# A change to a kernel

A Trainium2 kernel in raw Bass. Each change is traced through the code before it is run; then its result is given, and at the end why.

## The inputs

From the reference program:

~~~python
D_MODEL = 1024
BATCH = 1
SEQ = 256
DEPTH = 2
CHUNK = 64
N_LEFT_CHUNKS = 8
BAND = (N_LEFT_CHUNKS + 1) * CHUNK
HEAD_DIM = 64
N_HEADS_A = 8
N_HEADS_B = 8
A_W = N_HEADS_A * HEAD_DIM
B_W = N_HEADS_B * HEAD_DIM
MIX_W = A_W + B_W
REL_CLIP = 256
Q_BLOCK = 128
LRU_WIDTH = D_MODEL
LRU_BLOCKS = 4
LRU_BLOCK_W = LRU_WIDTH // LRU_BLOCKS
CONV_WIDTH = 4
LRU_C = 8.0
D_FF = -(-(8 * D_MODEL) // (3 * 256)) * 256
RMS_EPS = 1e-6
N_ATTN_LAYERS = (DEPTH + 1) // 2
N_REC_LAYERS = DEPTH // 2
N_ATTN_HEADS = D_MODEL // HEAD_DIM
N_DIFF_HEADS = N_ATTN_HEADS // 4
DIL_GROUPS = ((128, 1), (512, 4), (2048, 16))
HEADS_PER_DIL = (N_ATTN_HEADS - N_DIFF_HEADS) // len(DIL_GROUPS)
N_DIL_HEADS = HEADS_PER_DIL * len(DIL_GROUPS)
DIL_WIDTH = N_DIL_HEADS * HEAD_DIM
DIFF_QK_DIM = HEAD_DIM // 2
DIFF_QK_WIDTH = N_DIFF_HEADS * 2 * DIFF_QK_DIM
DIFF_V_WIDTH = N_DIFF_HEADS * HEAD_DIM
ATTN_IN_WIDTH = 3 * DIL_WIDTH + 2 * DIFF_QK_WIDTH + DIFF_V_WIDTH
BLOCK = 128
HGRN_HEADS = 8
def setup_inputs(seed=0):
    out = dict(first_inputs(seed))
    for name, value in second_inputs(seed + 1).items():
        if name != "x":
            out[name + "_2"] = value
    return out
def setup_inputs(seed=0):
    import zlib
    import numpy as np
    out = dict(_drawn_inputs(seed))
    spreads = {}
    factors = {'rg_b_a': 8.0,
     'rg_b_i': 8.0,
     'attn_norm_2': 7.052,
     'dil_q_gain_2': 8.0,
     'dil_k_gain_2': 8.0,
     'diff_q_gain_2': 4.808,
     'diff_k_gain_2': 5.316,
     'diff_lambda_q2_2': 5.207,
     'diff_lambda_k2_2': 3.546,
     'diff_out_gain_2': 5.576,
     'ffn_norm_2': 3.454,
     'hgrn_norm_2': 4.36,
     'hgrn_lb_logits_2': 3.228,
     'hgrn_out_gain_2': 3.561,
     'moe_norm_2': 3.072}
    for name, (base, spread) in spreads.items():
        noise = np.random.default_rng([zlib.crc32(name.encode()), seed]).standard_normal(out[name].shape)
        drawn = base * np.exp(spread * noise) if base else spread * noise
        out[name] = __import__('jax').numpy.asarray(drawn.astype(out[name].dtype))
    for name, factor in factors.items():
        out[name] = (out[name] * factor).astype(out[name].dtype)
    return out
~~~

## The kernel

This version passes the check below. Parts that the changes do not touch are left out, as marked.

~~~python
from contextlib import ExitStack
import concourse.bass as bass
from concourse import mybir
P = 128
D = 1024
SEQ = 256
KT = D // P
TT = SEQ // P
HD = 64
KEYS = P + SEQ
N_HEADS_A = 8
N_HEADS_B = 8
CHUNK = 64
REL_CLIP = 256
D_FF = 2816
CHUNKS_FF = (D_FF + 511) // 512
# ... lines 17 to 25 left out
NE = 8
# ... lines 27 to 31 left out
MASKED = 1e30
NS = 7
# ... lines 34 to 41 left out
AX = mybir.AxisListType
def build(nc, a, out):
    ctx = ExitStack()
    with ctx:
        def sb(name, shape, dt=F32):
            return ctx.enter_context(nc.sbuf_tensor(name, shape, dt))
        def sem(name):
            return ctx.enter_context(nc.semaphore(name))
# ... lines 50 to 57 left out
        ps = ctx.enter_context(nc.psum_tensor("ps", [P, 8, 512], F32))
# ... lines 59 to 66 left out
        XN = page(2).rearrange("p (t d) -> p t d", t=TT)
        HT = page(1).rearrange("p (k t) -> p k t", k=KT)
# ... lines 69 to 72 left out
        gpre = sb("gpre", [P, D])
# ... lines 74 to 76 left out
        ident = sb("ident", [P, P])
        ones128 = sb("ones128", [P, P])
        ones64 = sb("ones64", [P, P])
        ones32 = sb("ones32", [P, P])
        before = sb("before", [P, P])
# ... lines 82 to 84 left out
        dist = sb("dist", [P, 4, KEYS])
# ... lines 86 to 89 left out
        epscol = sb("epscol", [P, 2])
        sumsq = sb("sumsq", [P, 32])
        rstd = sb("rstd", [P, 32])
        neg_max = sb("neg_max", [P, 2, 16])
# ... lines 94 to 96 left out
        wrouter = sb("wrouter", [P, KT, NE])
# ... lines 98 to 131 left out
        landed = [sem(f"landed{s}") for s in range(NS)]
        x_in = [sem(f"x_in{t}") for t in range(TT)]
        rows_in = sem("rows_in")
# ... lines 135 to 140 stand in the diff
        ident_ok = sem("ident_ok")
        dist_ok = sem("dist_ok")
        mask_ok = sem("mask_ok")
        bias_ok = sem("bias_ok")
# ... lines 145 to 159 left out
        s_evac = sem("s_evac")
# ... lines 161 to 233 left out
        E_plan = project(E_w_in, several("F", 2304, 2) + several("H", 2816, 1) + several("F", 0, 6) + several("H", 1536, 3))
# ... lines 235 to 240 left out
        class Steps:
            def __init__(self, eng, s):
                self.eng, self.s, self.n = eng, s, 0
            def link(self, ins):
                self.n += 1
                ins.then_inc(self.s, 1)
                self.eng.wait_ge(self.s, self.n)
# ... lines 248 to 269 left out
        norm_gains = [("norm_mix_pre", 0), ("norm_ffn_pre", 0), ("norm_mix_pre", 1), ("norm_ffn_pre", 1),
# ... lines 271 to 284 left out
        def norm_sums(act, k, t):
            if k:
                act.wait_ge(s_x, 2 * (k - 1) + t + 1)
            else:
                act.wait_ge(x_in[t], 16)
            nc.scalar.activation(unread[:, t, :], X[:, t, :], ACT.Square, scale=float(D) ** -0.5,
                                 accum_out=sumsq[:, 2 * k + t:2 * k + t + 1]).then_inc(s_ss, 1)
# ... lines 292 to 301 left out
        def norm_gpsimd(pool, step, k, t):
            if 1 <= k <= 4:
                m = k - 1
                c = 16 + 4 * m + 2 * t
                pool.wait_ge(s_yss, 4 * m + 2 * t + 2)
                step.link(nc.gpsimd.tensor_scalar(sumsq[:, c:c + 1], sumsq[:, c:c + 1], sumsq[:, c + 1:c + 2], EPS, ALU.add, ALU.add))
                nc.gpsimd.tensor_tensor(rstd[:, 16 + 2 * m + t:17 + 2 * m + t], sumsq[:, c:c + 1], halves[:, 0:1],
                                        ALU.pow).then_inc(s_yrstd, 1)
            c = 2 * k + t
            pool.wait_ge(s_ss, c + 1)
            step.link(nc.gpsimd.tensor_scalar(sumsq[:, c:c + 1], sumsq[:, c:c + 1], EPS, None, ALU.add))
            nc.gpsimd.tensor_tensor(rstd[:, c:c + 1], sumsq[:, c:c + 1], halves[:, 0:1], ALU.pow).then_inc(s_rstd, 1)
        has_post = lambda k: 1 <= k <= 4
        def post_gain(dve, k, t):
# ... lines 316 to 318 left out
            for h in (1, 0):
# ... lines 320 to 322 left out
                nc.vector.tensor_tensor(XN[:, t, d], Y[:, t, d], gpost[:, d], ALU.mult).then_inc(s_yg, 1)
        def residual(dve, k, t):
            m = k - 1
            if has_post(k):
# ... lines 327 to 329 left out
                nc.vector.scalar_tensor_tensor(X[:, t, :], XN[:, t, :], rstd[:, c:c + 1], X[:, t, :],
                                               ALU.mult, ALU.add).then_inc(s_x, 1)
            else:
                dve.wait_ge(*y_done(m, t))
# ... lines 334 to 340 stand in the diff
                nc.vector.scalar_tensor_tensor(XN[:, t, d], X[:, t, d], rstd[:, c:c + 1], gpre[:, d],
                                               ALU.mult, ALU.mult).then_inc(s_xn, 1)
        def norm_low(dve, k, t):
# ... lines 344 to 346 left out
                return
            for h in range(2):
# ... lines 349 to 354 stand in the diff
                for kt in range(4):
                    mm = nc.tensor.transpose(ps[:, 4 + 2 * t + h, kt * P:(kt + 1) * P],
                                             XN[:, t, (4 * h + kt) * P:(4 * h + kt + 1) * P], ident[:, :])
# ... lines 358 to 405 left out
        def by_columns(pe, u, bank, fs=(0, 1), ts=(0, 1)):
# ... lines 407 to 423 left out
        def by_tokens(pe, u, bank, ts=(0, 1)):
# ... lines 425 to 454 left out
        def unit_tensor(pe, plan, j, banks, part=None):
# ... lines 456 to 462 left out
            bank = ps[:, banks[j], :]
# ... lines 464 to 497 left out
        def ffn_tensor(pe, n):
# ... lines 499 to 527 left out
            def turn(c, t, bank):
                pe.wait_ge(s_v, count_ff(n, c, t))
                for f in range(width_ff(c) // P):
                    mm = nc.tensor.transpose(ps[:, bank + t, f * P:(f + 1) * P], whole[:, t, f * P:(f + 1) * P], ident[:, :])
                mm.then_inc(s_ft, 1)
# ... lines 533 to 589 left out
        def ffn_scalar(act, n):
# ... lines 591 to 597 left out
            def high(c, t):
# ... lines 599 to 602 left out
                bank = ps[:, (0 if c == CHUNKS_FF - 1 else 2) + t, 0:w]
# ... lines 604 to 618 left out
        def ffn_vector(dve, n):
# ... lines 620 to 627 left out
            def low(c, t):
                dve.wait_ge(s_hh, count_ff(n, c, t))
                w = width_ff(c)
                bank = ps[:, (0 if c == CHUNKS_FF - 1 else 2) + t, 0:w]
# ... lines 632 to 653 left out
        def setup_gpsimd(pool, step):
            nc.gpsimd.iota(disti[:, 0:P], [[-1, P]], base=0, channel_multiplier=1)
            nc.gpsimd.iota(disti[:, P:], [[-1, SEQ]], base=P, channel_multiplier=1)
            nc.gpsimd.iota(distm[:, :], [[1, 3 * CAP]], base=0, channel_multiplier=0)
            nc.gpsimd.memset(ones128[:, :], 1.0)
            nc.gpsimd.memset(stickmask[:, :], 0.0)
            nc.gpsimd.memset(causal[:, :, :], 1.0)
            nc.gpsimd.memset(restart[:, :], 1.0)
            step.link(nc.gpsimd.memset(scores_T[:, :, :, :], 0.0))
            nc.gpsimd.tensor_copy(iota_j[:, :], distm[:, :]).then_inc(const_ok, 1)
            pool.wait_ge(const_ok, 1)
            for q in range(2):
                step.link(nc.gpsimd.affine_select(out=causal[64 * q:64 * q + 64], in_=causal[64 * q:64 * q + 64],
                                                  compare_op=ALU.is_ge, fill=0.0, base=0, pattern=[[0, 2], [1, CHUNK]],
                                                  channel_multiplier=-1))
            nc.gpsimd.memset(restart[:, :].rearrange("p (c t) -> p c t", t=CHUNK)[:, :, 0:1], 0.0)
            nc.gpsimd.affine_select(out=before[:, :], in_=ones128[:, :], compare_op=ALU.is_gt, fill=0.0, base=0,
                                    pattern=[[1, P]], channel_multiplier=-1)
            keys_select(stickmask, ALU.is_gt, 0, 1, -MASKED).then_inc(mask_ok, 1)
# ... lines 673 to 727 left out
        def params_last(dve, step):
# ... lines 729 to 736 left out
            nc.vector.tensor_scalar(neg_lam, neg_lam, -LAM_INIT, None, ALU.add).then_inc(params_ok, 1)
# ... lines 738 to 741 left out
        def setup_ln(act):
            act.wait_ge(exp_par, 2)
            nc.scalar.activation(e24, e24, ACT.Ln, bias=1.0).then_inc(exp_par, 1)
        QK = page(3, 2).rearrange("p (f t) -> p f t", t=SEQ)
# ... lines 746 to 750 left out
        A_bias = page(8, 2)[:, 0:8 * KEYS].rearrange("p (h k) -> p h k", h=8)
# ... lines 752 to 755 left out
        A_banks = (0, 1, 2, 3) + (0, 1) * 4
        A_head = lambda n: n + 8 if n < 8 else n - 8
# ... lines 758 to 763 stand in the diff
            def scores(m):
                pair_ = (2 * m, 2 * m + 1)
                pe.wait_ge(s_evac, (2, 2, 4, 4, 8, 8, 10, 10)[m])
# ... lines 767 to 777 left out
            def turn(m):
                for n in (2 * m, 2 * m + 1):
                    if n < 8:
                        pe.wait_ge(a_w, n // 4 + 1)
                    else:
                        pe.wait_ge(a_pn, n // 4 - 1)
                    if n >= 2:
                        pe.wait_ge(a_pt, n - 1)
                    if n == 8:
                        pe.wait_ge(s_evac, 12)
                    for c in range(3):
                        mm = nc.tensor.transpose(ps[:, A_turn_bank(n), c * P:(c + 1) * P],
                                                 A_sc[n // 4][:, n % 4, c * P:(c + 1) * P], ident[:, :])
                    mm.then_inc(a_t, 1)
            def values(m):
                pe.wait_ge(a_pt, 2 * m + 2)
                if m >= 2:
                    pe.wait_ge(a_ot, m - 1)
                if m == 4:
                    pe.wait_ge(s_evac, 12)
                for t in range(TT):
                    for n in (2 * m, 2 * m + 1):
                        g = A_head(n)
                        o = ps[HD * (n % 2):HD * (n % 2) + HD, 2 + m % 2, :]
                        mm = nc.tensor.matmul(o[:, t * P:SEQ], V[:, t, g * HD:(g + 1) * HD],
                                              A_pt[:, n % 2, t * SEQ:SEQ + t * P], start=(t == 0), stop=(t == 1))
                        if t:
                            mm.then_inc(a_pv, 1)
# ... lines 806 to 843 left out
        def A_scalar(act, step):
# ... lines 845 to 867 left out
            def exps(b):
                act.wait_ge(a_mx, b - 1)
                c0 = 4 * (b - 2)
                for i in range(4):
                    for t, c in enumerate((slice(0, P), slice(P, KEYS))):
                        ins = nc.scalar.activation(A_sc[b][:, i, c], A_sc[b][:, i, c], ACT.Exp,
                                                   bias=neg_max[:, t, c0 + i:c0 + i + 1],
                                                   accum_out=sums[:, t, c0 + i:c0 + i + 1])
                ins.then_inc(a_e, 1)
            def turned(n):
# ... lines 878 to 880 left out
                nc.scalar.activation(A_pt[:, n % 2, :], ps[:, A_turn_bank(n), 0:KEYS], ACT.Copy).then_inc(a_pt, 1)
# ... lines 882 to 906 left out
                turned(2 * m), turned(2 * m + 1)
            highs_to(act, A_out[3][0] + 1)
# ... lines 909 to 916 stand in the diff
                for n in ns:
                    dve.wait_ge(a_s, n + 1)
                    nc.vector.tensor_tensor(A_sc[n // 4][:, n % 4, :], ps[:, 4 + n % 2, 0:KEYS], stickmask[:, :],
                                            ALU.add).then_inc(a_sc, 1)
            def biased(*ns):
                for n in ns:
# ... lines 923 to 926 left out
                    nc.vector.tensor_tensor(sc[:, n % 4, P:KEYS], ps[:, 4 + n % 2, P:KEYS], A_bias[:, g, P:KEYS][:, ::-1],
                                            ALU.add).then_inc(a_sc, 1)
# ... lines 929 to 933 left out
            def softplus(b):
                dve.wait_ge(a_ln, b + 1)
                nc.vector.scalar_tensor_tensor(A_na, A_sc[b], 0.0, A_na, ALU.max, ALU.add).then_inc(a_sp, 1)
# ... lines 937 to 943 left out
            def log_weights(b):
                dve.wait_ge(a_cum, b + 1)
                nc.vector.tensor_tensor(A_sc[b], A_sc[b], A_na, ALU.subtract).then_inc(a_d, 1)
            def maxima(b):
# ... lines 948 to 950 left out
                nc.vector.tensor_reduce(neg_max[:, 1, c], A_sc[b][:, :, P:KEYS], AX.X, ALU.max, negate=True).then_inc(a_mx, 1)
# ... lines 952 to 967 left out
            stick_sums(0)
            stick_scores(6)
# ... lines 970 to 975 stand in the diff
            biased(9)
            stick_sums(1)
# ... lines 978 to 1042 left out
        def R_scalar(act, step):
            norm_scalar(act, 2)
            for j in range(4):
                act.wait_ge(*used(R_plan[j][1]))
                for f in range(2):
                    ins = nc.scalar.activation(R_xc[:, 2 * j + f, :], ps[:, j, f * SEQ:(f + 1) * SEQ], ACT.Identity,
                                               bias=column("conv_b", 2 * j + f),
                                               scale=column("conv_w", TAPS * KT + 2 * j + f))
                ins.then_inc(r_x, 1)
            for h in range(2):
                for j in range(4 * h, 4 * h + 4):
                    act.wait_ge(*gates_done(j))
                    bank = ps[:, 4 + j % 4, :]
# ... lines 1056 to 1070 left out
        def R_vector(dve, step):
            norm_vector(dve, 2)
            for u in range(4):
                dve.wait_ge(r_x, u + 1)
                for k in (2, 1, 0):
                    late = TAPS - k
                    for f in range(2):
                        v = R_xc[:, 2 * u + f, late:]
                        ins = nc.vector.scalar_tensor_tensor(v, ps[:, u, f * SEQ:(f + 1) * SEQ - late],
# ... lines 1080 to 1101 left out
            for n in range(4):
                dve.wait_ge(r_h, n + 1)
                dve.wait_ge(s_evac, R_plan[4 + n][2] + 1)
# ... lines 1105 to 1107 left out
        E_sc = [page(i)[:, c:c + 3 * KEYS].rearrange("p (n k) -> p n k", n=3) for i, c in ((7, 0), (8, 0), (2, 0), (9, 2 * KEYS))]
        E_pt = page(9)[:, 0:2 * KEYS].rearrange("p (n k) -> p n k", n=2)
        E_sq = page(10).rearrange("p (n k) -> p n k", k=512)
        E_rs = page(11).rearrange("p (n k) -> p n k", k=512)
        e_sq, e_nn, e_rt, e_inv, e_qn, e_s, e_sc, e_mx, e_e, e_r, e_pn, e_t, e_pt, e_pv, e_ot = (
            sem("e_" + n) for n in ("sq", "nn", "rt", "inv", "qn", "s", "sc", "mx", "e", "r", "pn", "t", "pt", "pv", "ot"))
        E_banks = (0, 1, 2, 3) + (0, 1) * 4
        heads_of = lambda x: [12 + x] if x < 4 else [x - 4, x, x + 4]
# ... lines 1116 to 1127 stand in the diff
            first_tokens(pe, 4, first_units(E_plan, 4))
            pe.wait_ge(const_ok, 2)
            def half(j, part):
# ... lines 1131 to 1136 stand in the diff
                    pe.wait_ge(s_evac, E_plan[2][2] + 1)
                nc.tensor.matmul(ps[:, 2, :], (ones32 if i < 2 else ones64)[:, :], E_sq[:, i % 4, :],
                                 start=True, stop=True).then_inc(e_nn, 1)
            def scores(x):
                pe.wait_ge(e_qn, 2)
                for n in range(2):
                    m = 2 * x + n
                    if m >= 2:
                        pe.wait_ge(e_sc, m - 1)
# ... lines 1146 to 1150 left out
                    nc.tensor.matmul(ps[:, E_score_bank(m), P:KEYS], QK[r, fq, P:SEQ], QK[r, fk, :], start=True, stop=True,
                                     tile_position=(r0, 0)).then_inc(e_s, 1)
            def pair_scores(p):
                x, n = pair_of(p)
# ... lines 1155 to 1167 stand in the diff
            def turned_weights(c, weights):
                if c >= 2:
                    pe.wait_ge(e_pt, c - 1)
                for b in range(3):
                    mm = nc.tensor.transpose(ps[:, 6 + c % 2, b * P:(b + 1) * P], weights[:, b * P:(b + 1) * P], ident[:, :])
                mm.then_inc(e_t, 1)
            def turn(x):
                pe.wait_ge(e_pn, x + 1)
                turned_weights(x, E_sc[x][:, 0, :])
            def pair_turn(p):
                x, n = pair_of(p)
                pe.wait_ge(e_pn, x + 2)
                for i in range(2):
                    turned_weights(pair_head(p) + i, E_sc[x % 4 + i][:, n, :])
            def values(x):
                head = 12 + x
# ... lines 1184 to 1189 stand in the diff
                nc.tensor.matmul(o[:, P:SEQ], V[:, 1, head * HD:(head + 1) * HD], E_pt[:, x % 2, SEQ:KEYS],
                                 start=False, stop=True).then_inc(e_pv, 1)
            def pair_values(p):
                x, n = pair_of(p)
                head = heads_of(x)[n]
                pe.wait_ge(e_pt, pair_head(p) + 2)
                if p == 0:
                    pe.wait_ge(s_evac, E_plan[11][2] + 1)
                    pe.wait_ge(e_rt, 9)
                else:
                    pe.wait_ge(e_ot, 3 + p)
                for t in range(TT):
                    for i in range(2):
                        v = V[:, t, (head + i) * HD:(head + i + 1) * HD]
                        mm = nc.tensor.matmul(ps[HD * i:HD * i + HD, 2 + p % 2, t * P:SEQ], v, E_pt[:, i, t * SEQ:SEQ + t * P],
                                              start=(t == 0), stop=(t == 1))
                        if t:
                            mm.then_inc(e_pv, 1)
# ... lines 1208 to 1211 left out
            half(6, 0), scores(0)
            half(6, 1), scores(1), sum_squares(4)
            half(7, 0), turn(0)
            half(7, 1), values(0), scores(2), sum_squares(5)
            half(8, 0), turn(1)
# ... lines 1217 to 1237 stand in the diff
        def E_scalar(act, step):
            norm_scalar(act, 4)
            def squares(i):
                if i < 8:
                    act.wait_ge(s_evac, E_plan[E_norm_unit[i]][2] + 1)
                else:
                    act.wait_ge(e_ot, 4)
                if i >= 4:
                    act.wait_ge(e_nn, i - 3)
                nc.scalar.activation(E_sq[:, i % 4, :], E_rows(i), ACT.Square).then_inc(e_sq, 1)
            def evac(j):
# ... lines 1249 to 1252 left out
                else:
                    c0 = 768 if j == 2 else 256 * (j - 9)
                    unit_scalar(act, E_plan, j, E_banks, V[:, :, c0:c0 + 256])
            def root(i):
                act.wait_ge(e_nn, i + 1)
                if i >= 4:
                    act.wait_ge(e_qn, i - 3)
                nc.scalar.activation(E_rs[:, i % 4, :], ps[:, 2, :], ACT.Sqrt, bias=epscol[:, 0:1],
                                     scale=1.0 / (HD // 2 if i < 2 else HD)).then_inc(e_rt, 1)
            def exps(x):
                act.wait_ge(e_mx, x + 1)
                sc = E_sc[x % 4]
                for t, c in enumerate(tile_cols):
# ... lines 1266 to 1270 left out
            def turned(c):
# ... lines 1272 to 1274 left out
                nc.scalar.activation(E_pt[:, c % 2, :], ps[:, 6 + c % 2, 0:KEYS], ACT.Copy).then_inc(e_pt, 1)
            def output(x):
                head = 12 + x
                r = slice(HD * (head % 2), HD * (head % 2) + HD)
                act.wait_ge(e_pv, x + 1)
                nc.scalar.activation(OT[r, head // 2, :], ps[r, 3, 0:SEQ], ACT.Copy).then_inc(e_ot, 1)
            def pair_output(p):
                x, n = pair_of(p)
                act.wait_ge(e_pv, pair_head(p) + 2)
                nc.scalar.activation(OT[:, heads_of(x)[n] // 2, :], ps[:, 2 + p % 2, 0:SEQ], ACT.Copy).then_inc(e_ot, 1)
# ... lines 1285 to 1310 left out
            evac(10)
            output(3)
# ... lines 1313 to 1326 stand in the diff
            dve.wait_ge(const_ok, 2)
            def normalise(i):
                dve.wait_ge(e_rt, i + 1)
                nc.vector.reciprocal(E_rs[:, i % 4, :], E_rs[:, i % 4, :]).then_inc(e_inv, 1)
                dve.wait_ge(e_inv, i + 1)
                nc.vector.scalar_tensor_tensor(E_rows(i), E_rows(i), E_gain[i], E_rs[:, i % 4, :], ALU.mult,
                                               ALU.mult).then_inc(e_qn, 1)
            def biased(x):
                sc = E_sc[x]
                for n in range(2):
                    m = 2 * x + n
                    dve.wait_ge(e_s, m + 1)
                    nc.vector.scalar_tensor_tensor(sc[:, n, :], dist[:, 3, :], -slope_of(12 + x), ps[:, E_score_bank(m), 0:KEYS],
                                                   ALU.mult, ALU.add).then_inc(e_sc, 1)
                dve.wait_ge(e_sc, 2 * x + 2)
                k = 2 * x
# ... lines 1343 to 1362 stand in the diff
                k = 2 * x
                if x < 4:
                    step.link(nc.vector.reciprocal(sums[:, :, k:k + 2], sums[:, :, k:k + 2]))
                    step.link(nc.vector.tensor_scalar(sums[:, :, k + 1:k + 2], sums[:, :, k + 1:k + 2], neg_lam, None, ALU.mult))
                    for t, c in enumerate(tile_cols):
                        ins = nc.vector.tensor_scalar(sc[:, 0, c], sc[:, 0, c], sums[:, t, k:k + 1], None, ALU.mult)
                    step.link(ins)
                    for t, c in enumerate(tile_cols):
                        ins = nc.vector.scalar_tensor_tensor(sc[:, 0, c], sc[:, 1, c], sums[:, t, k + 1:k + 2], sc[:, 0, c],
# ... lines 1372 to 1385 left out
            normalise(5)
            normalised(2)
            biased(3)
# ... lines 1389 to 1401 stand in the diff
        G_ls, G_mx, G_ad = (page(i).rearrange("p (u n) -> p u n", u=4) for i in (9, 10, 11))
        G_sq = page(5).rearrange("p (u n) -> p u n", u=4)
# ... lines 1404 to 1419 left out
        def G_tensor(pe):
            first_tokens(pe, 6, first_units(G_plan, 4))
            def half(j, part=None):
                unit_tensor(pe, G_plan, j, G_banks, part)
# ... lines 1424 to 1440 left out
            def states(h):
                pe.wait_ge(g_ks, h + 1)
                if h % 2 == 0:
                    pe.wait_ge(s_evac, G_evac(8 + h // 2))
# ... lines 1445 to 1464 left out
            def sum_squares(u):
                pe.wait_ge(g_sq, u + 1)
                if u == 0:
                    pe.wait_ge(g_at, HG)
                    pe.wait_ge(g_ks, HG)
                    pe.wait_ge(g_st, HG)
                nc.tensor.matmul(ps[:, G_norm_bank[u], :], ones128[:, :], G_sq[:, u, :], start=True, stop=True).then_inc(g_nn, 1)
# ... lines 1472 to 1489 left out
        def G_scalar(act, step):
# ... lines 1491 to 1501 left out
            for u in range(4):
                act.wait_ge(g_kk, u + 1)
                nc.scalar.activation(G_ad[:, u, :], G_ad[:, u, :], ACT.Exp).then_inc(g_ex2, 1)
                for f in (2 * u, 2 * u + 1):
                    nc.scalar.activation(G_k[:, f, :], G_ls[:, u, (f % 2) * SEQ:(f % 2 + 1) * SEQ], ACT.Exp,
                                         bias=ln_1lb[:, f:f + 1])
# ... lines 1508 to 1528 left out
            def keys(h):
# ... lines 1530 to 1567 left out
        def G_vector(dve, step):
# ... lines 1569 to 1606 left out
            def products(h):
# ... lines 1608 to 1613 left out
                for n, (x, y) in enumerate(((G_q, 0), (G_k, 1), (G_q, 3), (G_k, 2))):
                    ins = nc.vector.tensor_tensor(pr[:, n], x[:, h, :], e[:, y], ALU.mult)
# ... lines 1616 to 1627 left out
            def states(h):
# ... lines 1629 to 1633 left out
                nc.vector.scalar_tensor_tensor(st[:, 2], st[:, 1], G_dec[:, h, 2:3], ps[:, 6, 2 * P:3 * P],
                                               ALU.mult, ALU.add).then_inc(g_st, 1)
# ... lines 1636 to 1650 left out
            for u in range(4):
# ... lines 1652 to 1655 left out
                dve.wait_ge(s_evac, G_evac(12 + u))
                nc.vector.tensor_tensor(o, o, pair(G_g, u), ALU.mult).then_inc(g_y, 1)
        LOGIT, OH0, OH1, MASK, GATE, POS, TMP, CUM = (rt[:, n, :].rearrange("p (t e) -> p t e", t=TT) for n in range(8))
# ... lines 1659 to 1662 left out
        XNl = page_r(2).rearrange("p (t d) -> p t d", t=TT)
        XNh = page_r(7).rearrange("p (t d) -> p t d", t=TT)
# ... lines 1665 to 1667 left out
        M_y = page_r(5).rearrange("p (v d) -> p v d", v=2)
        M_sel = page_r(6)[:, 0:TT * CAP].rearrange("p (t j) -> p t j", t=TT)
        M_selT = page_r(6)[:, 256:256 + SEQ]
# ... lines 1671 to 1676 stand in the diff
        m_sel, m_ga, m_xh, m_xl, m_tr, m_st, m_sct, m_sc, m_yh, m_yl = (
            sem("m_" + n) for n in ("sel", "ga", "xh", "xl", "tr", "st", "sct", "sc", "yh", "yl"))
# ... lines 1679 to 1702 left out
        def split_high(act, i, k):
            act.wait_ge(landed[slot_of(k)], 16 * M_per_slot * i + (M_n0[slot_of(k)] + 16 * (k // NS + 1)))
            nc.scalar.activation(unit_parts(k)[0], ring[:, slot_of(k), 0:2048], ACT.Copy).then_inc(m_hi, 1)
        def split_low(dve, i, k):
            dve.wait_ge(m_hi, NU * i + (k + 1))
            high, low = unit_parts(k)
            nc.vector.tensor_tensor(low, ring[:, slot_of(k), 0:2048], high, ALU.subtract).then_inc(m_lo, 1)
# ... lines 1710 to 1713 left out
        def gather(pe, g):
            half, src = g // 2, (XNh, XNl)[g % 2]
# ... lines 1716 to 1721 left out
        def scatter(r, bank):
            for v in range(2):
                mm = nc.tensor.matmul(ps[:, bank, :], M_selT[:, r // 2 * P:(r // 2 + 1) * P],
                                      M_y[:, v, r % 2 * 512:(r % 2 + 1) * 512], start=(v == 0), stop=(v == 1))
            mm.then_inc(m_sct, 1)
        def M_tensor(pe):
# ... lines 1728 to 1739 stand in the diff
            nc.tensor.matmul(ps[:, 5, NE:2 * NE], before[:, :], MASK[:, 1, :], start=False, stop=True)
# ... lines 1741 to 1746 stand in the diff
            pe.wait_ge(m_sel, 1)
            gather(pe, 0)
# ... lines 1749 to 1752 left out
            def turn(i, c):
                pe.wait_ge(m_h, 4 * i + (c // 2 + 1))
                if c:
                    pe.wait_ge(m_ht, 7 * i + c)
                for f in range(4):
                    mm = nc.tensor.transpose(ps[:, 4, f * CAP:(f + 1) * CAP], M_h[:, c % 2, f * P:(f + 1) * P], ident[:, :])
                mm.then_inc(m_tt, 1)
# ... lines 1760 to 1772 left out
            def down_unit(i, k):
                kind, p, q = M_units[k]
                c, half = 2 * p + q // 2, q % 2
# ... lines 1776 to 1786 left out
            with pe.Fori(0, n * NE) as i:
                pe.wait_ge(m_xh, 2 * i + 2)
                pe.wait_ge(m_xl, 2 * i + 2)
                for k in range(NU):
                    if M_units[k][0] == DOWN_U:
                        down_unit(i, k)
                    else:
# ... lines 1794 to 1799 stand in the diff
                            pe.wait_ge(m_yl, i + 1)
                        scatter(r, 7)
                    if k in TURN_AT:
                        turn(i, TURN_AT[k])
# ... lines 1804 to 1815 left out
            pe.wait_ge(m_yl, n * NE + 1)
            pe.wait_ge(m_xl, n * (2 * NE) + 2)
            for r, bank in enumerate((7, 0, 1, 2)):
# ... lines 1819 to 1831 stand in the diff
            n = act.value_load(nblk[0:1, 0:1], min_val=1, max_val=2)
            def tokens_high(half, fills):
                act.wait_ge(m_ga, fills)
                nc.scalar.activation(XTE[:, 0, 4 * half:4 * half + 4].rearrange("p k j -> p (k j)"),
                                     ps[:, GATHER_BANK[2 * half], :], ACT.Copy).then_inc(m_xh, 1)
# ... lines 1837 to 1848 left out
            with act.Fori(0, n * NE) as i:
                for k in range(NU):
# ... lines 1851 to 1859 left out
                    if k == SELT_AT:
                        act.wait_ge(m_tr, i + 1)
                        nc.scalar.activation(M_selT, ps[:, 7, 0:SEQ], ACT.Copy).then_inc(m_st, 1)
# ... lines 1863 to 1867 left out
                nc.scalar.activation(M_y[:, 0, :].rearrange("p (h n) -> p h n", h=2), ps[:, 5:7, :], ACT.Copy).then_inc(m_yh, 1)
        def M_vector(dve, step):
# ... lines 1870 to 1884 stand in the diff
                if k == 1:
                    nc.vector.tensor_tensor(M_w[:, 1], M_top[:, 1], M_top[:, 0], ALU.subtract).then_inc(m_top, 1)
                step.link(nc.vector.tensor_tensor(onehot, src, M_top[:, k].to_broadcast([P, TT, NE]), ALU.is_equal))
                for t in range(TT):
                    ins = nc.vector.tensor_tensor_scan(CUM[:, t, :], onehot[:, t, :], onehot[:, t, :], 0.0, ALU.add, ALU.bypass)
                step.link(ins)
                step.link(nc.vector.scalar_tensor_tensor(onehot, CUM, 1.0, onehot, ALU.is_equal, ALU.mult))
                if k == 0:
# ... lines 1893 to 1901 stand in the diff
            nc.vector.scalar_tensor_tensor(POS, ps[:, 5, 0:2 * NE].rearrange("p (t e) -> p t e", t=TT), 1.0, MASK,
                                           ALU.add, ALU.mult).then_inc(m_route, 1)
            dve.wait_ge(m_route, 1)
            step.link(nc.vector.tensor_scalar(POS, POS, -1.0, None, ALU.add))
# ... lines 1906 to 1912 left out
            def tokens_low(half, fills):
                dve.wait_ge(m_ga, fills)
                nc.vector.tensor_copy(XTE[:, 1, 4 * half:4 * half + 4].rearrange("p k j -> p (k j)"),
                                      ps[:, GATHER_BANK[2 * half + 1], :]).then_inc(m_xl, 1)
# ... lines 1917 to 1927 left out
            def scattered(r, bank, e, done):
                x = X[:, r // 2, r % 2 * 512:(r % 2 + 1) * 512]
                nc.vector.scalar_tensor_tensor(x, ps[:, bank, :], GATE[:, r // 2, bass.ds(e, 1)], x,
                                               ALU.mult, ALU.add).then_inc(done, 1)
            def result(done):
                nc.vector.tensor_tensor(M_y[:, 1, :].rearrange("p (h n) -> p h n", h=2), ps[:, 5:7, :],
                                        M_y[:, 0, :].rearrange("p (h n) -> p h n", h=2), ALU.subtract).then_inc(done, 1)
            select(0, 0)
            dve.wait_ge(m_ex, 1)
            step.link(nc.vector.tensor_scalar(M_w[:, 0], M_w[:, 1], 1.0, None, ALU.add))
            step.link(nc.vector.reciprocal(M_w[:, 0], M_w[:, 0]))
            step.link(nc.vector.tensor_tensor(M_w[:, 1], M_w[:, 1], M_w[:, 0], ALU.mult))
            for k, onehot in enumerate((OH0, OH1)):
# ... lines 1941 to 1950 stand in the diff
            with dve.Fori(0, n * NE) as i:
                for k in range(NU):
                    if k + AHEAD < NU:
                        split_low(dve, i, k + AHEAD)
# ... lines 1955 to 1974 left out
            for r, bank in enumerate((7, 0, 1, 2)):
                dve.wait_ge(m_sct, n * (4 * NE) + (r + 1))
                x = X[:, r // 2, r % 2 * 512:(r % 2 + 1) * 512]
                nc.vector.scalar_tensor_tensor(x, ps[:, bank, :], GATE[:, r // 2, NE - 1:NE], x,
                                               ALU.mult, ALU.add).then_inc(m_out, 1)
        @block.sync
        def _(sp):
            x_rows = a["x"][0].rearrange("(t p) d -> p t d", p=P)
            sp.dma_start(X[:, 0, :], x_rows[:, 0, :]).then_inc(x_in[0], 16)
            for u, (shape, src) in enumerate(weights):
# ... lines 1985 to 1988 left out
                sp.dma_start(shape(slot_raw(u)), src).then_inc(landed[u % NS_EARLY], 16)
            def expert_load(e, k):
# ... lines 1991 to 2002 left out
                sp.dma_start(dst, src).then_inc(landed[slot_of(k)], 16)
# ... lines 2004 to 2031 left out
        def _(pool):
            step = Steps(pool, pool_step)
# ... lines 2034 to 2046 stand in the diff
                if 1 < k <= 4:
                    pool.wait_ge(s_x, 2 * (k - 1))
                    pool.dma_start(gpost[:, :], row_of(*post_gains[k - 1])).then_inc(gpost_in, 16)
                norm_gpsimd(pool, step, k, 0)
# ... lines 2051 to 2059 stand in the diff
            F_scalar(act, 1)
            E_scalar(act, step)
            F_scalar(act, 2)
# ... lines 2063 to 2065 left out
        def _(dve):
# ... lines 2067 to 2077 left out
        def _(pe):
# ... lines 2079 to 2100 left out
~~~

## The check

Each version is built for the chip and then run in the instruction-level simulator with its race detector on. The run must end, and the outputs must be finite and agree with the reference within bounds. A version can fail by a data race, a semaphore race, a deadlock, NaN or inf, wrong values, a read of memory that it has not written, or a refusal by the build. The simulator fills memory that was never written with NaN and refuses most reads of bytes that still belong to an earlier tile.

## Change 1, to the kernel above

~~~diff
--- before.py
+++ after.py
@@ -135,6 +135,7 @@
         small_in = sem("small_in")
         side_in = sem("side_in")
         gpre_in = sem("gpre_in")
+        gpre_first_in = sem("gpre_first_in")
         gpost_in = sem("gpost_in")
         s_out = sem("s_out")
         const_ok = sem("const_ok")
@@ -334,7 +335,10 @@
                 nc.vector.tensor_tensor(X[:, t, :], X[:, t, :], Y[:, t, :], ALU.add).then_inc(s_x, 1)
         def normalise_tokens(dve, k, t):
             c = 2 * k + t
-            dve.wait_ge(gpre_in, 16 * (k + 1))
+            if k:
+                dve.wait_ge(gpre_in, 16 * k)
+            else:
+                dve.wait_ge(gpre_first_in, 16)
             dve.wait_ge(s_rstd, c + 1)
             for h in range(2):
                 d = slice(512 * h, 512 * h + 512)
@@ -349,6 +353,9 @@
                 dve.wait_ge(s_hth, 4 * k + 2 * t + h + 1)
                 nc.vector.tensor_tensor(HTl[:, t, 4 * h:4 * h + 4, :].rearrange("p k n -> p (k n)"), ps[:, 4 + 2 * t + h, :],
                                         HTh[:, t, 4 * h:4 * h + 4, :].rearrange("p k n -> p (k n)"), ALU.subtract).then_inc(s_htl, 1)
+        def keep_busy(n, bank):
+            for _ in range(n):
+                nc.tensor.matmul(ps[:, bank, 0:P], ident[:, :], ident[:, :], start=True, stop=True)
         def norm_turn(pe, k, t):
             for h in range(2):
                 pe.wait_ge(s_xn, 4 * k + 2 * t + h + 1)
@@ -758,6 +765,7 @@
         A_turn_bank = lambda n: 6 + n % 2 if n < 8 else n % 2
         def A_tensor(pe):
             pe.wait_ge(ident_ok, 1)
+            keep_busy(18, 7)
             norm_turn(pe, 0, 0)
             def half(j, part):
                 unit_tensor(pe, A_plan, j, A_banks, part)
@@ -909,8 +917,6 @@
             output(7)
         def A_vector(dve, step):
             norm_vector(dve, 0)
-            dve.wait_ge(side_in, 16)
-            nc.vector.memset(A_bias[0:CHUNK, :, P:P + CHUNK], -MASKED).then_inc(bias_ok, 1)
             columns_vector(dve, step)
             params_first(dve, step)
             def stick_scores(*ns):
@@ -970,6 +976,8 @@
             log_weights(0)
             stick_scores(7)
             minus_abs(1)
+            dve.wait_ge(side_in, 16)
+            nc.vector.memset(A_bias[0:CHUNK, :, P:P + CHUNK], -MASKED).then_inc(bias_ok, 1)
             dve.wait_ge(bias_ok, 1)
             biased(8)
             softplus(1)
@@ -1116,12 +1124,13 @@
         pair_map = lambda p: 8 + 2 * p
         pair_head = lambda p: 4 + 2 * p
         pair_of = lambda p: (4 + 2 * (p // 3), p % 3)
+        pair_banks = lambda p: (2, 3) if p == 1 else (4, 5)
         E_gain = [gains[:, 1:2], column("diff_k_gain")] + [gains[:, 0:1]] * 3 + [column("dil_k_gain")] * 3 + [gains[:, 2:3]]
         E_row = (12, 14, 0, 2, 4, 6, 8, 10)
         E_norm_unit = (0, 1, 3, 4, 5, 6, 7, 8)
         slope_of = lambda head: 2.0 ** (-8.0 * (head + 1) / (N_DIL + N_DIFF))
         tile_cols = (slice(0, P), slice(P, KEYS))
-        E_score_bank = lambda m: 4 + m % 2 if m < 14 else m % 2
+        E_score_bank = lambda m: 4 + m % 2
         def E_rows(i):
             return (QK[:, E_row[i]:E_row[i] + 2, :] if i < 8 else OT[:, 6:8, :]).rearrange("p f t -> p (f t)")
         def E_tensor(pe):
@@ -1131,6 +1140,8 @@
                 unit_tensor(pe, E_plan, j, E_banks, part)
             def sum_squares(i):
                 pe.wait_ge(e_sq, i + 1)
+                if i == 8:
+                    pe.wait_ge(e_sc, 11)
                 if i:
                     pe.wait_ge(e_rt, i)
                 else:
@@ -1155,13 +1166,15 @@
                 m = pair_map(p)
                 f = heads_of(x)[n] // 2
                 pe.wait_ge(e_qn, 8)
-                if p == 3:
-                    pe.wait_ge(s_evac, E_plan[11][2] + 1)
-                pe.wait_ge(e_sc, m)
+                if p == 1:
+                    pe.wait_ge(e_rt, 8)
+                    pe.wait_ge(e_ot, 3)
+                else:
+                    pe.wait_ge(e_sc, m if p != 2 else m - 2)
                 for c, q, keys in ((slice(0, P), slice(0, P), slice(0, P)), (slice(P, KEYS), slice(P, SEQ), slice(0, SEQ))):
                     for i in range(2):
                         r = slice(HD * i, HD * i + HD)
-                        mm = nc.tensor.matmul(ps[:, E_score_bank(m + i), c], QK[r, f, q], QK[r, 6 + f, keys], start=True,
+                        mm = nc.tensor.matmul(ps[:, pair_banks(p)[i], c], QK[r, f, q], QK[r, 6 + f, keys], start=True,
                                               stop=True, tile_position=(HD * i, 0))
                         if c.start:
                             mm.then_inc(e_s, 1)
@@ -1184,6 +1197,8 @@
                 pe.wait_ge(e_pt, x + 1)
                 if x:
                     pe.wait_ge(e_ot, x)
+                if x == 3:
+                    pe.wait_ge(e_sc, 12)
                 o = ps[HD * (head % 2):HD * (head % 2) + HD, 3, :]
                 nc.tensor.matmul(o[:, 0:SEQ], V[:, 0, head * HD:(head + 1) * HD], E_pt[:, x % 2, 0:SEQ],
                                  start=True, stop=False)
@@ -1217,21 +1232,20 @@
             half(8, 1), values(1), scores(3), sum_squares(6)
             half(9, 0), turn(2), sum_squares(7)
             half(9, 1), values(2)
-            half(10, 0), turn(3), pair_scores(0)
-            half(10, 1), pair_scores(1), values(3)
-            half(11, 0), pair_scores(2), sum_squares(8)
-            half(11, 1)
-            for p in range(3):
+            half(10, 0), turn(3), pair_scores(0), pair_scores(1)
+            half(10, 1), pair_scores(2), values(3)
+            half(11, 0), pair_scores(3), sum_squares(8)
+            half(11, 1), pair_scores(4)
+            pair_turn(0)
+            pair_scores(5)
+            pair_values(0)
+            for p in range(1, 6):
                 pair_turn(p)
-                pair_scores(3 + p)
                 pair_values(p)
             pe.wait_ge(e_qn, 9)
-            pe.wait_ge(e_sc, 14)
+            pe.wait_ge(e_sc, 20)
+            pe.wait_ge(e_ot, 10)
             out_tensor(pe, E_out, 2, OT, 0, 0)
-            for p in range(3, 6):
-                pair_turn(p)
-                pair_values(p)
-            pe.wait_ge(e_ot, 10)
             for n in range(1, 4):
                 out_tensor(pe, E_out, 2, OT, n, 0)
             out_last_tokens(pe, E_out, 2, OT)
@@ -1313,14 +1327,15 @@
             squares(8)
             exps(4)
             exps(5)
-            root(8)
             evac(11)
             for p in range(6):
-                if p == 3:
+                if p == 2:
                     exps(6)
                     exps(7)
                 turned(pair_head(p)), turned(pair_head(p) + 1)
                 pair_output(p)
+                if p == 3:
+                    root(8)
             highs_to(act, E_out[3][0] + 1)
         def E_vector(dve, step):
             norm_vector(dve, 4)
@@ -1343,20 +1358,19 @@
                 for t, c in enumerate(tile_cols):
                     ins = nc.vector.tensor_reduce(neg_max[:, t, k:k + 2], sc[:, 0:2, c], AX.X, ALU.max, negate=True)
                 ins.then_inc(e_mx, 1)
-            def pair_biased(x):
+            def pair_biased(p):
+                x, n = pair_of(p)
                 dve.wait_ge(e_t, x - 2)
-                for n in range(3):
-                    for i in range(2):
-                        head, m = heads_of(x + i)[n], 8 + 6 * (x // 2 - 2) + 2 * n + i
-                        dve.wait_ge(e_s, m + 1)
-                        nc.vector.scalar_tensor_tensor(E_sc[x % 4 + i][:, n, :], dist[:, head // 4, :], -slope_of(head),
-                                                       ps[:, E_score_bank(m), 0:KEYS], ALU.mult, ALU.add).then_inc(e_sc, 1)
-                dve.wait_ge(e_sc, 14 + 6 * (x // 2 - 2))
                 for i in range(2):
-                    k = 2 * (x + i)
-                    for t, c in enumerate(tile_cols):
-                        ins = nc.vector.tensor_reduce(neg_max[:, t, k:k + 1], E_sc[x % 4 + i][:, :, c], AX.XY, ALU.max, negate=True)
-                    ins.then_inc(e_mx, 1)
+                    head, m = heads_of(x + i)[n], pair_map(p) + i
+                    dve.wait_ge(e_s, m + 1)
+                    nc.vector.scalar_tensor_tensor(E_sc[x % 4 + i][:, n, :], dist[:, head // 4, :], -slope_of(head),
+                                                   ps[:, pair_banks(p)[i], 0:KEYS], ALU.mult, ALU.add).then_inc(e_sc, 1)
+            def greatest(x):
+                dve.wait_ge(e_sc, 14 if x < 6 else 20)
+                for t, c in enumerate(tile_cols):
+                    ins = nc.vector.tensor_reduce(neg_max[:, t, 2 * x:2 * x + 1], E_sc[x % 4][:, :, c], AX.XY, ALU.max, negate=True)
+                ins.then_inc(e_mx, 1)
             def normalised(x):
                 sc = E_sc[x % 4]
                 dve.wait_ge(e_e, x + 1)
@@ -1389,13 +1403,20 @@
             normalise(6)
             normalised(3)
             normalise(7)
-            pair_biased(4)
+            for p in range(3):
+                pair_biased(p)
+            greatest(4)
+            greatest(5)
+            pair_biased(3)
             normalised(4)
             normalised(5)
-            normalise(8)
-            pair_biased(6)
+            pair_biased(4)
+            pair_biased(5)
+            greatest(6)
+            greatest(7)
             normalised(6)
             normalised(7)
+            normalise(8)
             lows_to(dve, E_out[3][0] + 1)
         G_q, G_k, G_b, G_g, G_o = (tiles(i) for i in (3, 4, 5, 7, 3))
         G_v = page(6).rearrange("p (t d) -> p t d", t=TT)
@@ -1671,6 +1692,7 @@
         ident_r = page_r(6)[:, 512:512 + P]
         m_lg, m_top, m_ex, m_mask, m_pos, m_route, m_out = (
             sem("m_" + n) for n in ("lg", "top", "ex", "mask", "pos", "route", "out"))
+        m_zero = sem("m_zero")
         m_ht32, m_nh, m_nl = (sem("m_" + n) for n in ("ht32", "nh", "nl"))
         m_hi, m_lo, m_used = (sem("m_" + n) for n in ("hi", "lo", "used"))
         m_sg, m_h, m_tt, m_hh, m_ht = (sem("m_" + n) for n in ("sg", "h", "tt", "hh", "ht"))
@@ -1728,12 +1750,16 @@
             pe.wait_ge(small_in, 16 * 5)
             for t in range(TT):
                 if t:
+                    keep_busy(12, 2)
                     norm_turn(pe, 7, 1)
+                    keep_busy(3, 2)
                 pe.wait_ge(m_ht32, 2 * t + 2)
                 for kt in range(KT):
-                    mm = nc.tensor.matmul(ps[:, 0, t * NE:(t + 1) * NE], HT[:, kt, t * P:(t + 1) * P], wrouter[:, kt, :],
-                                          start=(kt == 0), stop=(kt == KT - 1))
+                    mm = nc.tensor.matmul(ps[:, 0, t * 6 * NE:(t + 1) * 6 * NE].rearrange("p (r e) -> p r e", e=NE),
+                                          HT[:, kt, t * P:(t + 1) * P],
+                                          wrouter[:, kt:kt + 1, :].to_broadcast([P, 6, NE]), start=(kt == 0), stop=(kt == KT - 1))
             mm.then_inc(m_lg, 1)
+            keep_busy(8, 2)
             pe.wait_ge(m_mask, 1)
             nc.tensor.matmul(ps[:, 5, 0:NE], before[:, :], MASK[:, 0, :], start=True, stop=True)
             nc.tensor.matmul(ps[:, 5, NE:2 * NE], ones128[:, :], MASK[:, 0, :], start=True, stop=False)
@@ -1741,6 +1767,7 @@
             for t in range(TT):
                 mm = nc.tensor.matmul(ps[:, 5, 2 * NE:3 * NE], ones128[:, :], MASK[:, t, :], start=(t == 0), stop=(t == TT - 1))
             mm.then_inc(m_pos, 1)
+            keep_busy(8, 2)
             pe.wait_ge(m_route, 1)
             n = pe.value_load(nblk[0:1, 0:1], min_val=1, max_val=2)
             pe.wait_ge(m_nl, 2)
@@ -1794,6 +1821,8 @@
                         columns_unit(i, k)
                     if k in SCATTER_AT:
                         r = SCATTER_AT[k]
+                        if r == 0:
+                            pe.wait_ge(m_zero, 1)
                         if r:
                             pe.wait_ge(m_sc, 4 * i + r)
                         else:
@@ -1819,13 +1848,11 @@
                 scatter(r, bank)
         def M_scalar(act, step):
             split_high(act, 0, 0)
-            norm_sums(act, 7, 0)
-            split_high(act, 0, 1)
-            norm_sums(act, 7, 1)
-            split_high(act, 0, 2)
             for t in range(TT):
+                norm_sums(act, 7, t)
                 act.wait_ge(s_xn, 4 * 7 + 2 * t + 2)
                 nc.scalar.activation(XNh[:, t, :], XN[:, t, :], ACT.Copy).then_inc(m_nh, 1)
+                split_high(act, 0, 1 + t)
             act.wait_ge(m_top, 1)
             nc.scalar.activation(M_w[:, 1], M_w[:, 1], ACT.Exp).then_inc(m_ex, 1)
             act.wait_ge(m_route, 1)
@@ -1870,15 +1897,15 @@
             split_low(dve, 0, 0)
             for t in range(TT):
                 residual(dve, 7, t)
-                if t:
-                    split_low(dve, 0, 1)
                 normalise_tokens(dve, 7, t)
                 for h in range(2):
                     dve.wait_ge(s_tr, 4 * 7 + 2 * t + h + 1)
                     nc.vector.tensor_copy(HT[:, 4 * h:4 * h + 4, t * P:(t + 1) * P],
                                           ps[:, 4 + 2 * t + h, :].rearrange("p (k t) -> p k t", k=4)).then_inc(m_ht32, 1)
+                dve.wait_ge(m_nh, t + 1)
+                nc.vector.tensor_tensor(XNl[:, t, :], XN[:, t, :], XNh[:, t, :], ALU.subtract).then_inc(m_nl, 1)
             dve.wait_ge(m_lg, 1)
-            step.link(nc.vector.tensor_copy(LOGIT, ps[:, 0, 0:TT * NE].rearrange("p (t e) -> p t e", t=TT)))
+            step.link(nc.vector.tensor_copy(LOGIT, ps[:, 0, 0:TT * 6 * NE].rearrange("p (t r) -> p t r", t=TT)[:, :, 0:NE]))
             src = LOGIT
             for k, onehot in enumerate((OH0, OH1)):
                 step.link(nc.vector.tensor_reduce(M_top[:, k], src, AX.X, ALU.max))
@@ -1893,9 +1920,6 @@
                     step.link(nc.vector.scalar_tensor_tensor(TMP, OH0, -MASKED, LOGIT, ALU.mult, ALU.add))
                     src = TMP
             nc.vector.tensor_tensor(MASK, OH0, OH1, ALU.add).then_inc(m_mask, 1)
-            for t in range(TT):
-                dve.wait_ge(m_nh, t + 1)
-                nc.vector.tensor_tensor(XNl[:, t, :], XN[:, t, :], XNh[:, t, :], ALU.subtract).then_inc(m_nl, 1)
             dve.wait_ge(m_pos, 1)
             step.link(nc.vector.tensor_reduce(M_cnt[0:1, 0:1], ps[0:1, 5, 2 * NE:3 * NE], AX.X, ALU.max))
             step.link(nc.vector.tensor_scalar(nblk[0:1, 0:1], M_cnt[0:1, 0:1], float(CAP), 1.0, ALU.is_gt, ALU.add))
@@ -1941,10 +1965,9 @@
                 ins = nc.vector.tensor_tensor(onehot, onehot, M_w[:, k].to_broadcast([P, TT, NE]), ALU.mult)
             step.link(ins)
             step.link(nc.vector.tensor_tensor(GATE, OH0, OH1, ALU.add))
-            nc.vector.tensor_copy(ident_r, ident[:, :])
-            nc.vector.memset(M_selT.bitcast(F32), 0.0)
-            step.link(nc.vector.memset(M_y.bitcast(F32), 0.0))
+            step.link(nc.vector.tensor_copy(ident_r, ident[:, :]))
             nc.vector.memset(M_cnt[:, 1:2], 0.0).then_inc(m_yl, 1)
+            split_low(dve, 0, 1)
             tokens_low(0, 2)
             tokens_low(1, 4)
             split_low(dve, 0, 2)
@@ -2034,13 +2057,13 @@
             bias = a["attn_rel_bias"]
             setup_gpsimd_first(pool, step)
             row_of = lambda name, i: a[name][i].partition_broadcast(P)
-            pool.dma_start(gpre[:, :], row_of(*norm_gains[0])).then_inc(gpre_in, 16)
+            norm_gpsimd(pool, step, 0, 0)
+            norm_gpsimd(pool, step, 0, 1)
+            setup_gpsimd(pool, step)
+            pool.wait_ge(landed[2], 16)
             pool.dma_start(A_bias, bass.AP(tensor=bias.tensor, offset=1,
                                            ap=[[1, P], [2 * REL_CLIP + 1, N_HEADS_A], [1, KEYS]])).then_inc(side_in, 16)
             pool.dma_start(gpost[:, :], row_of(*post_gains[0])).then_inc(gpost_in, 16)
-            norm_gpsimd(pool, step, 0, 0)
-            norm_gpsimd(pool, step, 0, 1)
-            setup_gpsimd(pool, step)
             for k in range(1, 8):
                 pool.wait_ge(s_xn, 4 * k)
                 pool.dma_start(gpre[:, :], row_of(*norm_gains[k])).then_inc(gpre_in, 16)
@@ -2051,9 +2074,12 @@
                 norm_gpsimd(pool, step, k, 1)
                 if k == 2:
                     distances_gpsimd(pool, step)
+            step.link(nc.gpsimd.memset(M_selT.bitcast(F32), 0.0))
+            nc.gpsimd.memset(M_y.bitcast(F32), 0.0).then_inc(m_zero, 1)
         @block.scalar
         def _(act):
             step = Steps(act, act_step)
+            act.dma_start(gpre[:, :], a[norm_gains[0][0]][norm_gains[0][1]].partition_broadcast(P)).then_inc(gpre_first_in, 16)
             A_scalar(act, step)
             F_scalar(act, 0)
             R_scalar(act, step)
~~~

### Trace

1. Hunks in order.
- New semaphore `gpre_first_in`. `normalise_tokens` waits on it for k=0 and on `gpre_in` at 16*k otherwise.
- `keep_busy` adds dummy matmuls: 18 in bank 7 in A, 12, 3, 8 and 8 in bank 2 in M.
- The `side_in` wait and the `A_bias` memset move to just before `biased(8)`.
- `pair_banks` gives p=1 banks (2,3), others (4,5). `E_score_bank` loses its 0/1 case.
- `sum_squares(8)`, `values(3)` and `pair_scores` get new waits.
- E's PE order changes: all pair scores earlier, `out_tensor(...,0,0)` after all pairs.
- E's ACT order: `root(8)` moves from before `evac(11)` into the pair loop after p=3, and `exps(6)`, `exps(7)` move to p=2.
- E's DVE: `pair_biased(p)` per pair, new `greatest(x)`, `normalise(8)` last.
- M: `m_zero`, router logits repeated six times, reordered splits, `XNl` per tile, zeroing of `M_selT` and `M_y` on Pool.
- Pool: the `A_bias` and `gpost` DMAs come after `setup_gpsimd` behind `landed[2]`. ACT loads the first `gpre`.

2. Does the gpre count fit? ACT's DMA gives `gpre_first_in` 16. Pool's loop starts at k=1, so loads k=1, 2, 7 bring `gpre_in` to 16, 32, 112. The waits `16 * k` are 16, 32, 112. The k=1 load waits `s_xn` 4, which DVE raises only after reading the first row, itself behind `gpre_first_in`. Counts agree.

3. `keep_busy(18, 7)` follows `pe.wait_ge(ident_ok, 1)`, and `ident` is its only input. Nothing printed reads bank 7 before `norm_turn(0,1)` overwrites it on the same engine; the Trainium skill's tensor engine page has matmuls complete in program order.

4. Is `A_bias` ready when read? DVE waits `side_in` 16, memsets, increments `bias_ok`, waits it, then runs `biased(8)`. Pool's `landed[2]` wait at 16 is met by the first slot-2 load, which does not need Pool's bias DMA by any printed line. The line of `weights` behind that slot is left out. No printed cycle here.

5. E score banks. `biased(0..3)` gives `e_sc` 8. `pair_biased(p)` gives 10, 12, 14, 16, 18, 20.
- p=0: m=8, banks 4,5, waits `e_sc` 8, so maps 6 and 7 have been read.
- p=1: m=10, banks 2,3, waits `e_rt` 8 (root(7) has read bank 2) and `e_ot` 3 (output(2) has read bank 3).
- p=2: m=12, banks 4,5, waits `m - 2` = 10, the end of pair 0.
- p=3, 4, 5 wait 14, 16, 18, the ends of pairs 2, 3, 4.
- `values(3)` writes bank 3 after `e_sc` 12. `sum_squares(8)` writes bank 2 after `e_sc` 11.
Every reuse of a bank here has its reader's count.

6. Who lets PE into `pair_values(0)`? The body is not touched by any hunk: 
`if p == 0: pe.wait_ge(s_evac, E_plan[11][2] + 1)` and `pe.wait_ge(e_rt, 9)`.
The only printed increment of `e_rt` is the end of `root(i)`, one each. `root(0)` to `root(7)` give 8, as `sum_squares(i)` with `pe.wait_ge(e_rt, i)` also shows. The ninth must come from `root(8)`, because `root(i)` waits `e_nn` i+1 = 9, which only `sum_squares(8)` gives, behind `e_sq` 9 from `squares(8)`. That rules out an earlier hidden `root(8)` before `squares(8)`.

7. Where is `root(8)` on ACT now? After `squares(8)`, `exps(4)`, `exps(5)`, `evac(11)`, the loop runs:
- p=0: `turned(4), turned(5)`, then `pair_output(0)`, which has `act.wait_ge(e_pv, pair_head(p) + 2)` = 4+2 = 6.
- p=3: `turned(10), turned(11)`, `pair_output(3)`, then `root(8)`.
ACT is one in-order queue, so `root(8)` cannot start before `pair_output(0)` passes.

8. Can `e_pv` reach 6 otherwise? `values(0..3)` give 4. `pair_values(0)` gives 5 and 6 from its two `mm.then_inc(e_pv, 1)`. PE's order is `pair_turn(0)`, `pair_scores(5)`, `pair_values(0)`, then p=1 on. PE stands at `e_rt` 9 with `e_rt` = 8 and `e_pv` = 4; ACT stands at `e_pv` 6. Each waits for the other. In the old order `root(8)` stood before `evac(11)`, hence before the pair loop, so the wait was met.

9. Does PE get that far, or stop earlier? `pair_scores(5)` waits `e_sc` 18, the end of `pair_biased(4)`. DVE needs `normalised(4)` and `normalised(5)` first, fed by `exps(4)` and `exps(5)`, which ACT runs before its loop. `greatest(4)`, `greatest(5)` need `e_sc` 14, present after three pairs. `pair_biased(3)` needs `e_t` 2, and `pair_biased(4)` needs `e_t` x-2 = 4, given by `turn(3)`. So PE reaches `pair_values(0)` and stops there. DVE later stops too, at `normalised(6)`, since `exps(6)` is at p=2 on ACT.

10. Remaining places, briefly. `out_tensor(...,0,0)` waits `e_qn` 9, `e_sc` 20 and `e_ot` 10, a superset of the old condition. In M, `M_y` and `M_selT` are zeroed after Pool's `s_ss` 16, which follows residual(7,1), so G's users of pages 5 and 6 are done; PE's first scatter waits `m_zero`. Logits are read as `[:, :, 0:NE]` of two 48-wide groups at 0 and 48, as written, and group t=1's start clears bits, not the data of t=0. `XNl` overlays `XN` and follows `s_tr` and `m_nh`, so both readers of `XN[:, t]` have ended. `split_low(0,1)` needs `m_hi` 2, which ACT gives without waiting on it. The ACT write of `M_selT` follows `m_tr`; the lines that place that transpose are left out.

11. Weighing. The cycle of steps 6 to 8 does not depend on timing: ACT needs `e_pv` 6 before `root(8)`, and PE needs `e_rt` 9 before giving `e_pv` 5. No earlier fault was found in phases A, F and R. The forecast is that the run stops in phase E with PE and ACT waiting on each other.

Verdict before the run: it deadlocks (chance of passing: 3 in 100).

### Result

The version deadlocked.

~~~text
DeadlockException: Deadlock detected!
simulate(): machine quiescent with 36 timeline(s) still parked — deadlock:
  core 0 I-1027: parked on SemWait { wait: SyncWait { sync_type: semaphore, id: 127, ant_name: Some("s_ss"), wait_mode: sem_ge_imm, wait_value: Some(11), wait_reg: None }, receive_overhead_ns: 35 }
  core 0 I-1726: parked on SemWait { wait: SyncWait { sync_type: semaphore, id: 189, ant_name: Some("e_pv"), wait_mode: sem_ge_imm, wait_value: Some(6), wait_reg: None }, receive_overhead_ns: 8 }
  core 0 I-298: parked on SemWait { wait: SyncWait { sync_type: semaphore, id: 135, ant_name: Some("w_used"), wait_mode: sem_ge_imm, wait_value: Some(109), wait_reg: None }, receive_overhead_ns: 0 }
  core 0 I-3136: parked on SemWait { wait: SyncWait { sync_type: semaphore, id: 184, ant_name: Some("e_e"), wait_mode: sem_ge_imm, wait_value: Some(7), wait_reg: None }, receive_overhead_ns: 7 }
[cut]
~~~

## Trying a fix

Steps 6 to 8 found it. I-1726, parked on `e_pv` 6, is ACT in `pair_output(0)`; PE's `e_rt` 9 falls in the cut part. The moved `root(8)` is the fault: `pair_values(0)` overwrites bank 2, which `root(8)` must read first, so dropping the wait would be wrong.

~~~diff
--- before.py
+++ after.py
@@ -1328,4 +1328,5 @@
             exps(4)
             exps(5)
+            root(8)
             evac(11)
             for p in range(6):
@@ -1335,6 +1336,4 @@
                 turned(pair_head(p)), turned(pair_head(p) + 1)
                 pair_output(p)
-                if p == 3:
-                    root(8)
             highs_to(act, E_out[3][0] + 1)
         def E_vector(dve, step):
~~~

`root(8)` now needs only `e_nn` 9 and `e_qn` 5. PE reaches `sum_squares(8)` through `pair_scores(3)`, whose `e_sc` 14 DVE gives without ACT's later work, so `e_rt` reaches 9 before the pair loop. `exps(6)` at p=2 has its scores from `pair_scores(5)`. The new order in E closes no cycle by the printed waits. What remains is phase M, not yet run: bank 2 under `keep_busy` and the zeroing on Pool rest partly on left-out lines. Chance of passing: 74 in 100.

The patched version passed the check.

The run confirms that E gets past its pair loop and that the whole program matches the reference; it was not run on a chip. The patch cures the fault and keeps the guard on bank 2. It gives up the late `root(8)`: `evac(11)` and the pair loop stand behind that read again. The forecast's "What remains is phase M, not yet run" is too narrow: the end of E, the F block after it and G had not run either. No hunk was tested alone.

## Why change 1 failed

The rule comes from the code: semaphore counts along two in-order queues. An increment must not stand behind a wait that can be met only after the increment has been received. The original kernel has the same PE wait; `root(8)` before `evac(11)`, ahead of the pair loop, protected it. A chip would hang too (not run); the Trainium skill's hang page lists unsatisfiable semaphore waits as a cause.

The trace in hindsight. The forecast was right. Steps 6 to 8 decided it, and their counts hold. Step 9 has one false count: "`pair_biased(3)` needs `e_t` 2". `pair_of(3)` is (6, 0), so `dve.wait_ge(e_t, x - 2)` needs 4; `turn(0)` to `turn(3)` supply it, so the outcome stands. Step 1's "all pair scores earlier" is too wide: `pair_scores(0)` keeps its place after `turn(3)`, and only pairs 1 to 5 move; nothing later rests on it. Its claim that DVE stops at `normalised(6)` is confirmed by `e_e` 7. Step 4 rested on the left-out `weights` and step 10 on left-out transpose lines; the patched version, which keeps those edits, settles both for the check. The trace named no second fault, and the run of the patched version showed none.

To carry over. When an instruction that increments a semaphore moves later on its queue, find each wait that needs that increment and check that no wait it now stands behind depends on what follows that wait. If the wait guarded a PSUM bank, removing it requires another guard, another bank or another quadrant of that bank.
